# A change to a kernel

A Trainium2 kernel in raw Bass. Each change is traced through the code before it is run; then its result is given, and at the end why.

## The inputs

From the reference program:

~~~python
D_MODEL = 1024
BATCH = 1
SEQ = 256
DEPTH = 2
GRID_W = 64
CTX_LEN = 256
HEAD_DIM = 64
BLOCK = 128
WINDOW = 128
ROPE_BASE = 10000.0
NORM_EPS = 1e-6
NEG_INF = -1e30
N_BRANCH = 4
BRANCH_WIDTH = 256
RW_HEADS = 4
RW_WIDTH = RW_HEADS * HEAD_DIM
RW_DECAY_LORA = 64
RW_AAA_LORA = 64
RW_MV_LORA = 32
RW_GATE_LORA = 128
RW_GN_EPS = 64e-5
SW_HEADS = 4
SW_KV_HEADS = 2
MLA_HEADS = 4
MLA_NOPE = 64
MLA_ROPE = 32
MLA_V = 64
MLA_Q_RANK = 256
MLA_KV_RANK = 128
GA_HEADS = 4
GA_KV_HEADS = 2
D_FF = 3584
N_EXPERTS = 8
TOP_K = 2
D_FF_EXPERT = 3584
MOE_BLOCK = 128
IN_WIDTHS = (4 * RW_WIDTH,
             SW_HEADS * HEAD_DIM, SW_KV_HEADS * HEAD_DIM, SW_KV_HEADS * HEAD_DIM,
             MLA_Q_RANK, MLA_KV_RANK, MLA_ROPE,
             GA_HEADS * HEAD_DIM, GA_KV_HEADS * HEAD_DIM, GA_KV_HEADS * HEAD_DIM,
             N_BRANCH * D_MODEL)
kernel_name = 'hybrid_flow_backbone'
~~~

The reference program's inputs, by name, type and shape:

~~~text
x: float32 [1, 256, 1024]
c: float32 [1, 1024]
ctx: float32 [1, 256, 1024]
c_ctx: float32 [1024]
w_mod: float32 [2, 1024, 6144]
b_mod: float32 [2, 6144]
norm1: float32 [2, 1024]
norm2: float32 [2, 1024]
w_in: float32 [2, 1024, 6560]
w_branch: float32 [2, 4, 256, 1024]
w_out: float32 [2, 1024, 1024]
rw_mu: float32 [2, 2, 1024]
rw_w0: float32 [2, 2, 256]
rw_w1: float32 [2, 2, 256, 64]
rw_w2: float32 [2, 2, 64, 256]
rw_a0: float32 [2, 2, 256]
rw_a1: float32 [2, 2, 256, 64]
rw_a2: float32 [2, 2, 64, 256]
rw_v0: float32 [1, 256]
rw_v1: float32 [1, 256, 32]
rw_v2: float32 [1, 32, 256]
rw_g1: float32 [2, 256, 128]
rw_g2: float32 [2, 128, 256]
rw_k_k: float32 [2, 256]
rw_k_a: float32 [2, 256]
rw_r_k: float32 [2, 256]
rw_ln_w: float32 [2, 256]
rw_ln_b: float32 [2, 256]
sw_sink: float32 [2, 4]
mla_q_norm: float32 [2, 256]
mla_w_uq: float32 [2, 256, 384]
mla_kv_norm: float32 [2, 128]
mla_w_ukv: float32 [2, 128, 512]
ga_q_norm: float32 [2, 64]
ga_k_norm: float32 [2, 64]
ffn_w1: float32 [1, 1024, 3584]
ffn_w3: float32 [1, 1024, 3584]
ffn_w2: float32 [1, 3584, 1024]
moe_router: float32 [1, 1024, 8]
moe_w1: float32 [1, 8, 1024, 3584]
moe_w3: float32 [1, 8, 1024, 3584]
moe_w2: float32 [1, 8, 3584, 1024]
final_norm: float32 [1024]
~~~

## The kernel

This version passes the check below. Parts that the changes do not touch are left out, as marked.

~~~python
import numpy as np
import concourse.bass as bass
from concourse import mybir
from contextlib import ExitStack
P = 128
D = 1024
KD = D // P
CTX = 256
LAT = 256
TOK = CTX + LAT
DEPTH = 2
UW = 2048
# ... lines 13 to 18 left out
HD = 64
# ... lines 20 to 22 left out
PAIRS = FF // UC
SLOTS = 128
MOE_UNITS = 3 * PAIRS
AHEAD = 3
# ... lines 27 to 110 left out
        rows, cols = key
# ... lines 112 to 115 left out
    def tick(self, sem, *step):
        self.count[sem.name] = self.count.get(sem.name, 0) + 1
        self.marks[step] = (sem.name, self.count[sem.name])
        return sem, 1
# ... lines 120 to 125 left out
def backbone(nc, wstream, small, vecs, consts, router, xin, out, known):
# ... lines 127 to 129 left out
    with ctx:
# ... lines 131 to 163 left out
        rs = sb("rs", [P, 4])
        bank = [ctx.enter_context(nc.psum_tensor(f"bank{i}", [P, TOK], F32)) for i in range(8)]
# ... lines 166 to 174 left out
        tick = book.tick
# ... lines 176 to 179 left out
        def T(i, n=1):
            return arena[:, i, :] if n == 1 else arena[:, i:i + n, :]
        def V(name, i=0, n=1):
            return vec[:, VEC[name] + i:VEC[name] + i + n]
        def C(name, n=128, at=0):
            return cn[:, CN[name] + at:CN[name] + at + n]
# ... lines 186 to 260 left out
        def part(name, shape, at):
            return nc.alloc_sbuf_tensor_at(name, shape, F32R, offset=at)
        def tile_at(i):
            return arena_at + 4 * TOK * i
        wh = part("weights_high", [P, 4, HALF], high_at)
        ring_low = part("weights_low", [P, RING, UW], ring_at)
        more = T(25, 12).rearrange("p a b -> p (a b)").rearrange("p (s w) -> p s w", s=MOE_RING - RING)
        more_low = part("more_weights_low", [P, MOE_RING - RING, UW], tile_at(25))
        def split_tiles(name, i, n=KD):
            return part(name, [P, n, TOK], tile_at(i))
        h_low = part("h_low", [P, KD, TOK], hT_at)
        h_parts = {"rwkv": (split_tiles("h_high_rwkv", 28), split_tiles("h_low_rwkv", 36)),
                   "attention": (split_tiles("h_high_attention", 28), split_tiles("h_low_attention", 36)),
                   "gates": (split_tiles("h_high_gates", 8), h_low),
# ... lines 275 to 281 left out
            return (ring[:, s, :], ring_low[:, s, :]) if s < RING else (more[:, s - RING, :], more_low[:, s - RING, :])
        more_high = part("more_weights_high", [P, UW], tile_at(37))
        def moe_high(q):
            a = q % AHEAD
            return more_high[:, :] if a == 2 else wh[:, 2 * a:2 * a + 2, :].rearrange("p a w -> p (a w)")
        def half_at(j):
            u, b = HALVES[j]
            return u, slice(b * HALF, (b + 1) * HALF)
        xh = part("tokens_high", [P, KD, SLOTS], tile_at(8))
        xl = part("tokens_low", [P, KD, SLOTS], tile_at(10))
        gh = part("hidden_high", [P, FT, SLOTS], tile_at(14))
# ... lines 293 to 301 stand in the diff
        def per_pass(s):
            return MOE_UNITS if s is moe_used else book.known.get(("pass", s.name), 1)
        def in_pass(i, *step):
            name, value = book.known.get(step, ("e_products", 1))
            s = by_name[name]
            return s, (i + 1) * per_pass(s) + value
        block = ctx.enter_context(nc.Block())
        @block.sync
        def _(sp):
            sp.dma_start(vec[:], vecs).then_inc(vec_loaded, 16)
            for u in range(RING):
# ... lines 313 to 328 left out
            with sp.Fori(1, EXPERTS * MOE_UNITS // MOE_RING) as i:
                for s in range(MOE_RING):
                    sp.wait_ge(moe_used, MOE_RING * i + (MOE_UNITS + s - MOE_RING + 1))
# ... lines 332 to 334 left out
            def load(first, j, q):
                s = q % MOE_RING
                sp.wait_ge(moe_used, j * MOE_UNITS + ((EXPERTS + 1) * MOE_UNITS + q - MOE_RING + 1))
                sp.dma_start(moe_slot(s)[0], wstream[first + q]).then_inc(moe_loaded[s], 16)
            def first_unit(j):
                e = sp.value_load(over_i[0:1, bass.ds(j + 1, 1)], min_val=0, max_val=EXPERTS - 1)
                return sp.snap(e * MOE_UNITS + DENSE_UNITS)
            first = first_unit(0)
            for q in range(AHEAD):
                load(first, 0, q)
            with sp.If(again > 0):
                with sp.Fori(0, again) as j:
                    first = first_unit(j)
                    for q in range(AHEAD, MOE_UNITS):
                        load(first, j, q)
                    first = first_unit(j + 1)
                    for q in range(AHEAD):
# ... lines 352 to 357 left out
        def _(pe):
            def mm(o, lhsT, rhs, first=True, last=True):
                return nc.tensor.matmul(o, lhsT, rhs, start=first, stop=last)
# ... lines 361 to 375 left out
            def project(o, w, stage, l, cols, width=P):
                high, low = h_parts[stage]
                for k in range(KD):
                    pe.wait_ge(*done("h low", stage, l, k))
                    left = (w[0][:, k * P:k * P + width], w[1][:, k * P:k * P + width])
                    ins = three(o, left, (high[:, k, cols], low[:, k, cols]), k == 0, k == KD - 1)
# ... lines 382 to 391 left out
            def mod_turn(l, m, half, b):
                pe.wait_ge(*done("mod row", l, m))
                for c in range(2):
                    at = (half * 2 + c) * P
                    ins = mm(bank[b][:, UC + 2 * c:UC + 2 * c + 2], T(ROWS)[:, at:at + P], C("sel", 2))
# ... lines 397 to 410 left out
            def mean_square(tag, cols, b=0, some=range(KD)):
                for k in some:
                    pe.wait_ge(*done("square", tag, k))
                    ins = mm(bank[b][:, cols], C("ones"), T(NSQ[tag[0]] + k)[:, cols], k == 0, k == KD - 1)
                if KD - 1 in some:
                    ins.then_inc(*tick(products, "mean square", tag))
            def mean_square_of_sum(tag, cols, b):
                pe.wait_ge(*done("square added", tag, KD - 2))
                mm(bank[b][:, cols], C("ones"), T(NSQ[tag[0]])[:, cols], True, False)
                pe.wait_ge(*done("square", tag, KD - 1))
                mm(bank[b][:, cols], C("ones"), T(NSQ[tag[0]] + KD - 1)[:, cols], False, True)\
                    .then_inc(*tick(products, "mean square", tag))
            def project_two(o, stage, l, *steps):
                halves = [next_half() for _ in range(2)]
                high, low = h_parts[stage]
                for k in range(KD):
                    pe.wait_ge(*done("h low", stage, l, k))
                    at = slice(k * P, (k + 1) * P)
                    for b, (j, *w) in enumerate(halves):
                        ins = three(o[b][:], (w[0][:, at], w[1][:, at]), (high[:, k, :], low[:, k, :]), k == 0, k == KD - 1)
# ... lines 431 to 477 left out
            def kk_sums(l):
                for j in range(2):
                    pe.wait_ge(*done("decay", l, 0, j))
                    pe.wait_ge(*done("kk square", l, j))
                    mm(bank[4 + j][:], C("heads"), T(KDIR_ + j)).then_inc(*tick(products, "kk sum", l, j))
# ... lines 483 to 491 left out
            def turn_v(l):
                pe.wait_ge(*done("v", l, 1))
                for c in range(NCH):
# ... lines 495 to 499 left out
                    if c % 2:
                        ins.then_inc(*tick(products, "v turned", l, c // 2))
# ... lines 502 to 622 left out
            def solve(l, n):
# ... lines 624 to 632 left out
                pe.wait_ge(*done("masked D", l, n))
                pe.wait_ge(*done("C", l, n))
# ... lines 635 to 672 left out
                ins.then_inc(*tick(products, "bk turned", l, n))
# ... lines 674 to 698 left out
            def attention_in(l):
# ... lines 700 to 706 left out
                def head_sum(j):
                    pe.wait_ge(*done("group end", l, 7))
                    mm(bank[4 + j][:, own_cols], C("heads"), T(Y_ + j)[:, own_cols]).then_inc(*tick(products, "y sum", l, j))
# ... lines 710 to 761 left out
                def values(b):
# ... lines 763 to 766 left out
                    high, low = h_parts["attention"]
# ... lines 768 to 817 left out
            def attention(l):
# ... lines 819 to 846 left out
                def head(n):
                    br, q, nk, _, hs = pairs[n]
                    for s in range(2):
                        pe.wait_ge(*done("turned", l, n, s))
# ... lines 851 to 860 left out
                def turn(n):
                    for s in range(2):
                        pe.wait_ge(*done("probs", l, n, s))
                        if n:
                            pe.wait_ge(*done("turned", l, n - 1, s))
                        for b in range(pairs[n][2] // P):
                            ins = nc.tensor.transpose(bank[4 + s][:, b * P:(b + 1) * P],
                                                      T(PB[n % 3 * 2 + s])[:, b * P:(b + 1) * P], C("ident"))
# ... lines 869 to 888 left out
            def gate_product(l, n):
# ... lines 890 to 895 left out
                half_done(project(bank[n % 4][:, cols], w, "gates", l, cols), j, "gate product", l, n)
# ... lines 897 to 992 left out
            for i in range(4):
                for k in range(4):
                    ins = nc.tensor.transpose(bank[2 + i][:, k * P:(k + 1) * P],
                                              hT[:, i % 2 * 4 + k, CTX + i // 2 * P:CTX + (i // 2 + 1) * P], C("ident"))
                ins.then_inc(*tick(products, "tokens turned", i))
            pe.wait_ge(*done("picks"))
            mm(bank[6][:, 0:8], C("tri"), picked[:, 0, :])
            mm(bank[6][:, 8:16], C("ones"), picked[:, 0, :], True, False)
            mm(bank[6][:, 8:16], C("tri"), picked[:, 1, :], False, True)
            mm(bank[6][:, 16:24], C("ones"), picked[:, 0, :], True, False)
            mm(bank[6][:, 16:24], C("ones"), picked[:, 1, :], False, True).then_inc(*tick(products, "ranks"))
            def gather_tokens(b):
                for k in range(4):
                    for t in range(2):
                        ins = mm(bank[b][:, k * P:(k + 1) * P], ftm[:, t, (4 * b + k) * P:(4 * b + k + 1) * P],
                                 pm[:, 0, t, :], t == 0, t == 1)
# ... lines 1009 to 1015 stand in the diff
                    high, low = moe_high(q), moe_slot(q)[1]
                    mm(o, left[0], high[:, cols], first, False)
                    mm(o, left[0], low[:, cols], False, False)
                    return mm(o, left[1], high[:, cols], False, last)
                book.again(moe_used)
                def turn_hidden(p):
                    pe.wait_ge(*in_pass(i, "hidden", p))
                    pe.wait_ge(*(in_pass(i, "hidden low", p - 2) if p >= 2 else in_pass(i - 1, "hidden low", PAIRS - 2 + p)))
                    for c in range(2):
                        ins = nc.tensor.transpose(bank[5 - 3 * (p % 2)][:, c * P:(c + 1) * P],
                                                  ghid[:, p % 2, c * P:(c + 1) * P], C("ident"))
                    ins.then_inc(*tick(e_products, "hidden turned", p))
                def scatter_last(g):
                    if g < 2:
                        pe.wait_ge(*in_pass(i - 1, "y kept", g))
                        pe.wait_ge(*in_pass(i - 1, "gathered low", g))
                    else:
                        pe.wait_ge(*in_pass(i, "added", g - 2))
                    scatter_rows(g).then_inc(*tick(e_products, "scattered", g))
                for p in range(PAIRS):
                    for b in range(2):
                        q = 2 * p + b
                        pe.wait_ge(*(in_pass(i, "low", q) if q >= AHEAD else in_pass(i - 1, "next low", q)))
                        if q == 0:
                            pe.wait_ge(*in_pass(i - 1, "gathered low", 1))
                        if b == 0:
                            pe.wait_ge(*(in_pass(i, "hidden", p - 2) if p >= 2 else in_pass(i - 1, "hidden", PAIRS - 2 + p)))
                        for k in range(4):
                            ins = three(bank[3 + p % 2][:], (xh[:, 4 * b + k, :], xl[:, 4 * b + k, :]),
                                        slice(k * TOK, (k + 1) * TOK), q, b == 0 and k == 0, b == 1 and k == 3)
                        ins.then_inc(*tick(moe_used, "spent", q))
                    if p:
                        turn_hidden(p - 1)
                    if p == 1:
                        for g in range(2):
                            scatter_last(g)
                    if p == 2:
                        for g in range(2, 4):
                            scatter_last(g)
                    if p == 3:
# ... lines 1056 to 1062 stand in the diff
                    pe.wait_ge(*(in_pass(i, "added", 3) if b else in_pass(i, "gates kept")))
                    gather_tokens(b).then_inc(*tick(e_products, "gathered", b))
                for q in range(PAIRS):
                    if q == 0:
                        pe.wait_ge(*in_pass(i - 1, "y kept", 0))
                        pe.wait_ge(*in_pass(i - 1, "y kept", 1))
                        pe.wait_ge(*in_pass(i, "hidden low", PAIRS - 3))
                    if q >= PAIRS - 2:
                        pe.wait_ge(*in_pass(i, "hidden low", q))
                    pe.wait_ge(*in_pass(i, "low", 2 * PAIRS + q))
                    for c in range(2):
                        for n in range(2):
                            ins = three(bank[6 + n][:], (gh[:, 2 * q + c, :], gl[:, 2 * q + c, :]),
                                        slice(c * D + n * 512, c * D + n * 512 + 512), 2 * PAIRS + q,
                                        q == 0 and c == 0, q == PAIRS - 1 and c == 1)
                    ins.then_inc(*tick(moe_used, "spent", 2 * PAIRS + q))
# ... lines 1079 to 1082 left out
            pe.sem_inc(moe_used, MOE_UNITS)
            pe.wait_ge(*done("tokens kept", 3))
            pe.wait_ge(*done("first picked"))
            for b in range(2):
                gather_tokens(b).then_inc(*tick(products, "first gathered", b))
# ... lines 1088 to 1095 left out
            for g in range(4):
                if g >= 2:
                    pe.wait_ge(*done("last added", g - 2))
                else:
                    pe.wait_ge(*in_pass(again + (EXPERTS - 1), "y kept", g))
                    pe.wait_ge(*in_pass(again + (EXPERTS - 1), "gathered low", g))
# ... lines 1102 to 1106 left out
        def _(act):
            act.dma_start(cn[:, 0:FIRST_CN], consts[:, 0:FIRST_CN]).then_inc(const_loaded, 16)
            def f(o, i, func, **kw):
                return nc.scalar.activation(o, i, func, **kw)
            def own():
                act.wait_ge(scalars, book.reached(scalars))
            def root(o, i, scale, eps, *step):
                f(o, i, ACT.Sqrt, scale=scale, bias=eps).then_inc(*tick(scalars, *step))
            def square(tag, k, cols):
                f(T(NSQ[tag[0]] + k)[:, cols], xT[:, k, cols], ACT.Square).then_inc(*tick(scalars, "square", tag, k))
            def rms_root(tag, cols, b):
                act.wait_ge(*done("mean square", tag))
                root(T(NR[tag[0]])[:, cols], bank[b][:, cols], 1.0 / D, V("eps"), "root", tag)
# ... lines 1120 to 1132 left out
            def h_high(stage, l, k, cols):
                high, _ = h_parts[stage]
                f(high[:, k, cols], hT[:, k, cols], ACT.Copy).then_inc(*tick(scalars, "h high", stage, l, k))
            def modulate(l, which, cols_of, stage=None, some=range(KD)):
                for k in some:
# ... lines 1138 to 1140 left out
                    for n, (cols, s) in enumerate(cols_of):
                        ins = f(hT[:, k, cols], hT[:, k, cols], ACT.Identity, scale=gain[:, l, which - 1, k, s:s + 1],
# ... lines 1143 to 1151 left out
            def weights_high(upto):
                while split[0] < upto:
# ... lines 1154 to 1159 left out
                    f(wh[:, j % 4, :], ring[:, u % RING, cols], ACT.Copy).then_inc(*tick(scalars, "weights high", j))
            act.wait_ge(vec_loaded, 16)
            f(csil[:, :, 0:2], V("c", 0, 16).rearrange("p (s k) -> p k s", s=2), ACT.Silu).then_inc(*tick(scalars, "silu c"))
            def mod_row(l, m, half, b):
                act.wait_ge(*done("mod row product", l, m))
                f(T(ROWS)[:, half * UC:(half + 1) * UC], bank[b][:, 0:UC], ACT.Copy).then_inc(*tick(scalars, "mod row", l, m))
# ... lines 1166 to 1191 left out
            for l in range(DEPTH):
# ... lines 1193 to 1198 left out
                def inner():
                    for n, (name, func, dst) in enumerate((("w1", ACT.Tanh, TH_), ("a1", ACT.Copy, AH_),
                                                           ("g1", ACT.Sigmoid, GH_), ("v1", ACT.Copy, VH_))[:3 + l]):
# ... lines 1202 to 1213 left out
                def exps(d, j):
# ... lines 1215 to 1219 left out
                    f(ar_of[d][:, j, :, 0, :], by_chunk(excl[0]), ACT.Exp, scale=excl[1])
                    f(ar_of[d][:, j, :, 1, :], by_chunk(incl[0]), ACT.Exp, scale=incl[1])
                    f(X(d, TMP_, j), X(d, inv[0], j), ACT.Exp, scale=inv[1]).then_inc(*tick(scalars, "exps", l, d, j))
                    if j:
                        f(edec[:, d], half[:, d], ACT.Exp).then_inc(*tick(scalars, "chunk decay", l, d))
                def gates_up():
                    for j in range(2):
                        act.wait_ge(*done("g product", l, j))
                        f(T(G_ + j), bank[6 + j][:], ACT.Copy).then_inc(*tick(scalars, "g", l, j))
# ... lines 1229 to 1232 left out
                for i, t in enumerate(IN_ORDER):
# ... lines 1234 to 1236 left out
                    f(T(RAW[i]), bank[i % 4][:], ACT.Copy).then_inc(*tick(scalars, "f", l, t))
                    f(T(R_ + t), bank[i % 4][:], ACT.Copy, scale=mu0[:, t:t + 1]).then_inc(*tick(scalars, "f0", l, t))
# ... lines 1239 to 1252 left out
                for i in range(2):
                    act.wait_ge(*done("v turned", l, i))
                    f(T(VT_ + i), bank[6 + i][:], ACT.Copy).then_inc(*tick(scalars, "v tokens", l, i))
# ... lines 1256 to 1260 left out
                def copy(o, i, name, n):
                    act.wait_ge(*done(name[1], l, n))
                    f(o, i, ACT.Copy).then_inc(*tick(scalars, name[0], l, n))
# ... lines 1264 to 1267 left out
                def across(n):
# ... lines 1269 to 1273 left out
                    ins.then_inc(*tick(scalars, "C", l, n))
# ... lines 1275 to 1277 left out
                def solve(n):
# ... lines 1279 to 1288 left out
                    act.wait_ge(*done("bk turned", l, n))
# ... lines 1290 to 1293 left out
                    f(bk_of[n % 2], bank[2][:], ACT.Copy).then_inc(*tick(scalars, "bk", l, n))
# ... lines 1295 to 1358 left out
                for h in range(4):
                    act.wait_ge(*done("q up", l, h))
                    f(T(QC + h)[0:96, cols], bank[4 + h][0:96, cols], ACT.Copy).then_inc(*tick(scalars, "q taken", l, h))
                taken(7)
                for h in range(4):
                    act.wait_ge(*done("k up", l, h))
                    f(T(KC + h)[0:HD, :], bank[4 + h][0:HD, :], ACT.Copy).then_inc(*tick(scalars, "k taken", l, h))
# ... lines 1366 to 1370 left out
                for h in range(4):
                    act.wait_ge(*done("roped", l, 4))
                    f(T(KC + h)[HD:96, :], T(KPE)[HD:96, :], ACT.Copy).then_inc(*tick(scalars, "kpe spread", l, h))
                for i in range(2):
                    act.wait_ge(*done("values product", l, i))
                    for n, tile in enumerate((GAV, SWV)):
                        ins = f(T(tile)[:, i * UC:(i + 1) * UC].rearrange("p (b f) -> p b f", b=2),
                                bank[2 + i][:].rearrange("p (b n f) -> p n b f", b=2, n=2)[:, n], ACT.Copy)
                    ins.then_inc(*tick(scalars, "values taken", l, i))
                for i in range(2):
                    act.wait_ge(*done("v up", l, i))
                    f(T(VC + i), bank[6 + i][:], ACT.Copy).then_inc(*tick(scalars, "v taken", l, i))
                pairs, mods = pairs_of(l), ATTENTION_MODS[l]
                scale = [HD ** -0.5, 96 ** -0.5, HD ** -0.5]
                def probs(n):
# ... lines 1386 to 1391 left out
                    for s in range(2):
# ... lines 1393 to 1395 left out
                        f(T(PB[n % 3 * 2 + s])[:, 0:nk], bank[u][:, 0:nk], ACT.Exp, scale=scale[br], bias=nm[:, u:u + 1],
                          accum_out=dn[:, u:u + 1]).then_inc(*tick(scalars, "exp", l, n, s))
                def turned(n):
                    nk = pairs[n][2]
                    for s in range(2):
# ... lines 1401 to 1403 left out
                        f(T(PTB + s)[:, 0:nk], bank[4 + s][:, 0:nk], ACT.Copy).then_inc(*tick(scalars, "turned", l, n, s))
# ... lines 1405 to 1408 left out
                for n in range(steps_of(l)):
                    if mods_at(l, n):
                        row_of(mods_at(l, n)[0])
                    if 2 <= n < len(pairs) + 2:
                        turned(n - 2)
# ... lines 1414 to 1420 left out
                    for k in gate_tiles_of(l, n):
                        if k == 0:
                            act.wait_ge(*done("head", l, len(pairs) // 3 - 1))
                        h_high("gates", l, k, cols)
# ... lines 1425 to 1427 left out
                def y_part(y):
                    act.wait_ge(*(done("branch a", l, y) if y < 2 else done("head out", l, len(pairs) - 1, 1)))
                    f(y_high[y // 4][:, y % 4, cols], T(y)[:, cols], ACT.Copy).then_inc(*tick(scalars, "y high", l, y))
                def m_part(k):
                    act.wait_ge(*done("merged", l, k // 2 * 8 + 6 + k % 2))
                    f(m_high[:, k, cols], T(MT + k)[:, cols], ACT.Copy).then_inc(*tick(scalars, "m high", l, k))
# ... lines 1434 to 1449 left out
                if l == 0:
# ... lines 1451 to 1457 left out
                    for k in range(FT):
# ... lines 1459 to 1462 left out
                        f(hid_high[:, k % 4, :], T(k), ACT.Copy).then_inc(*tick(scalars, "hidden high", l, k))
            for q in range(AHEAD):
                act.wait_ge(moe_loaded[q], 16)
                f(moe_high(q), moe_slot(q)[0], ACT.Copy).then_inc(*tick(scalars, "first high", q))
            for i in range(4):
                act.wait_ge(*done("tokens turned", i))
                f(ftm[:, i // 2, i % 2 * 512:i % 2 * 512 + 512], bank[2 + i][:], ACT.Copy)\
                    .then_inc(*tick(scalars, "tokens kept", i))
            act.wait_ge(*done("top two"))
            f(topd[:], topd[:], ACT.Exp).then_inc(*tick(scalars, "top exp"))
            def expert_pass(i):
                def keep(o, src, after, *name):
                    act.wait_ge(*in_pass(i, *after))
                    f(o, src, ACT.Copy).then_inc(*tick(e_scalars, *name))
                def high(q):
                    act.wait_ge(moe_loaded[q % MOE_RING], i * (16 * MOE_UNITS // MOE_RING) + 16 * (q // MOE_RING + 1))
                    act.wait_ge(*in_pass(i, "spent", q - AHEAD))
                    f(moe_high(q), moe_slot(q)[0], ACT.Copy).then_inc(*tick(e_scalars, "high", q))
                def next_high(q):
                    act.wait_ge(moe_loaded[q], (i + 1) * (16 * MOE_UNITS // MOE_RING) + 16)
                    act.wait_ge(*in_pass(i, "spent", MOE_UNITS - AHEAD + q))
                    f(moe_high(q), moe_slot(q)[0], ACT.Copy).then_inc(*tick(e_scalars, "next high", q))
                def keep_hidden(p):
                    keep(gh[:, 2 * p:2 * p + 2, :],
                         bank[5 - 3 * (p % 2)][:, 0:LAT].rearrange("p (k t) -> p k t", k=2), ("hidden turned", p),
                         "hidden kept", p)
                for p in range(PAIRS):
                    high(2 * p + AHEAD)
                    act.wait_ge(*in_pass(i, "spent", 2 * p + 1))
                    act.wait_ge(*(in_pass(i, "hidden", p - 2) if p >= 2 else in_pass(i - 1, "hidden", PAIRS - 2 + p)))
                    f(gact[:, p % 2, :], bank[3 + p % 2][:, 0:UC], ACT.Silu).then_inc(*tick(e_scalars, "silu", p))
                    high(2 * p + AHEAD + 1)
# ... lines 1495 to 1501 stand in the diff
                for q in range(2 * PAIRS + AHEAD, MOE_UNITS):
                    high(q)
# ... lines 1504 to 1513 stand in the diff
                act.wait_ge(*done("first gathered", b))
                f(xh[:, 4 * b:4 * b + 4, :], bank[b][:].rearrange("p (k t) -> p k t", k=4), ACT.Copy)\
                    .then_inc(*tick(scalars, "first kept", b))
            own()
            act.sem_inc(e_scalars, per_pass(e_scalars))
            with act.Fori(0, EXPERTS) as i:
                expert_pass(i)
            act.wait_ge(*done("over"))
            again = act.value_load(over_i[0:1, 0:1], min_val=0, max_val=3)
            with act.If(again > 0):
                with act.Fori(0, again) as j:
                    book.again(e_scalars)
# ... lines 1526 to 1528 left out
        def _(dve):
# ... lines 1530 to 1537 left out
                ins.then_inc(*tick(vectors, "chain", fresh[0]))
                own()
            def gains(l, which, pair=None):
                first, count = (0, KD) if pair is None else (2 * pair, 2)
                dve.wait_ge(*done("mod", l, (MOD_UNITS - 1 if which else EARLY_MODS - 1) if pair is None else
                                  EARLY_MODS // 2 + pair))
                sc = modT[:, l, 24 * which + 8 + first:24 * which + 8 + first + count, :]
                g = V(("norm1", "norm2")[which], KD * l + first, count).unsqueeze(2).to_broadcast([P, count, 2])
                step(vx.scalar_tensor_tensor(gain[:, l, which, first:first + count], sc, 1.0, g, ALU.add, ALU.mult),
                     "gains", l, which, first // 2)
                if pair is None:
                    for other in range(1, KD // 2):
# ... lines 1550 to 1557 stand in the diff
                early = tag == ("n1", 0)
                if early:
                    gains(0, 0, 0)
                    gains(0, 0, 1)
                for k in range(KD + 4 if stage else KD):
                    if k >= 4 and stage:
                        if early and k in (8, 10):
                            gains(0, 0, k // 2 - 2)
                            if k == 10:
                                weights_low(1)
                        h_low(stage, l, k - 4, slice(0, TOK))
                    if k < KD:
                        step(vx.tensor_tensor(hT[:, k, cols], xT[:, k, cols], T(NR[tag[0]])[:, cols], ALU.mult), "x scaled", tag, k)
            split = [0]
            def weights_low(upto):
                while split[0] < upto:
# ... lines 1574 to 1576 left out
                    dve.wait_ge(*done("weights high", j))
                    step(vx.tensor_tensor(ring_low[:, u % RING, cols], ring[:, u % RING, cols],
                                          wh[:, j % 4, :].bitcast(F32), ALU.subtract), "weights low", j)
            def h_low(stage, l, k, cols):
                high, low = h_parts[stage]
                dve.wait_ge(*done("h high", stage, l, k))
                step(vx.tensor_tensor(low[:, k, cols], hT[:, k, cols], high[:, k, cols].bitcast(F32), ALU.subtract),
# ... lines 1584 to 1640 left out
            def values(l, j):
                if l == 0:
                    step(vx.tensor_copy(vfirst[:, j, :], T(V_ + j)), "v", l, j)
                else:
                    dve.wait_ge(*done("v gate", l, j))
                    chain(vx.tensor_tensor(vfirst[:, j, :], vfirst[:, j, :], T(V_ + j), ALU.subtract))
# ... lines 1647 to 1651 left out
            def running_sums(l, d, j):
# ... lines 1653 to 1655 left out
                for c in range(NCH):
                    cc = slice(c * CH, (c + 1) * CH)
                    ins = vx.tensor_tensor_scan(s[:, cc], C("ones"), w[:, cc], 0.0, ALU.mult, ALU.add)
                chain(ins)
            def centred_sums(l, d, j):
# ... lines 1661 to 1663 left out
                chain(vx.tensor_tensor(q, q, half[:, d, j, :].unsqueeze(2).to_broadcast([P, NCH, CH]), ALU.subtract))
                step(vx.tensor_tensor(w, s, w, ALU.subtract), "sums", l, d, j)
# ... lines 1666 to 1740 left out
            def mask_blocks(l, n):
# ... lines 1742 to 1745 left out
                for p in range(2):
# ... lines 1747 to 1750 left out
                    vx.tensor_tensor(EC[:, 0, own_heads], x[:, 0], mask("far" + low, HD, 2), ALU.mult)                        .then_inc(*tick(vectors, "masked D", l, n))
                dve.wait_ge(*done("masked D", l, n))
# ... lines 1753 to 1875 left out
            def attention(l):
                pairs = pairs_of(l)
                scale = [HD ** -0.5, 96 ** -0.5, HD ** -0.5]
# ... lines 1879 to 1931 left out
            def merge(l):
                cols = slice(lo(l), TOK)
                at = LAYER_START[l]
                for y in range(KD):
                    weights_low(at + GATE_AT + y // 2 + 4)
                    dve.wait_ge(*done("y high", l, y))
                    step(vx.tensor_tensor(y_low[:, y, cols], T(y)[:, cols], y_high[y // 4][:, y % 4, cols].bitcast(F32),
                                          ALU.subtract), "y low", l, y)
                def m_low_part(k):
                    dve.wait_ge(*done("m high", l, k))
                    step(vx.tensor_tensor(m_low[:, k, cols], T(MT + k)[:, cols], m_high[:, k, cols].bitcast(F32),
                                          ALU.subtract), "m low", l, k)
# ... lines 1944 to 1973 left out
            for l in range(DEPTH):
# ... lines 1975 to 1986 left out
                if l == 0:
# ... lines 1988 to 1996 left out
                    for k in range(FT):
                        weights_low(at + DOWN_AT + k + 1)
                        dve.wait_ge(*done("hidden high", l, k))
                        step(vx.tensor_tensor(hid_low[:, k, :], T(k), hid_high[:, k % 4, :].bitcast(F32), ALU.subtract),
# ... lines 2001 to 2011 left out
            for n, pick in enumerate((pick1, pick2)):
                chain(vx.reduce_max(top[:, n, :], logit[:], AX.X))
                chain(vx.tensor_tensor(pick[:], logit[:], top[:, n, :].unsqueeze(2).to_broadcast([P, 2, 8]), ALU.is_equal))
                for t in range(2):
                    ins = vx.tensor_tensor_scan(scan8[:, t, :], C("ones", 8), pick[:, t, :], 0.0, ALU.mult, ALU.add)
# ... lines 2017 to 2020 left out
            step(vx.tensor_tensor(topd[:], top[:, 1, :], top[:, 0, :], ALU.subtract), "top two")
# ... lines 2022 to 2025 left out
            def rest(q):
                raw, low = moe_slot(q)
                return vx.tensor_tensor(low, raw, moe_high(q).bitcast(F32), ALU.subtract)
            def pick_tokens(e):
                for t in range(2):
                    ins = vx.tensor_scalar(pm[:, 0, t, :], C("iota", SLOTS), pass_rank[:, t, bass.ds(e, 1)], None,
                                           ALU.is_equal)
                return ins
            dve.wait_ge(*done("first high", 0))
# ... lines 2035 to 2037 left out
            chain(vx.tensor_scalar(rank8[:], rank8[:], 1.0, None, ALU.subtract))
            chain(vx.tensor_copy(pass_rank[:, :, 0:EXPERTS], rank8[:]))
            step(pick_tokens(0), "first picked")
            for q in range(1, AHEAD):
                dve.wait_ge(*done("first high", q))
                rest(q)
            for b in range(2):
                dve.wait_ge(*done("first kept", b))
                step(vx.tensor_tensor(xl[:, 4 * b:4 * b + 4, :], bank[b][:].rearrange("p (k t) -> p k t", k=4),
                                      xh[:, 4 * b:4 * b + 4, :].bitcast(F32), ALU.subtract), "first low", b)
            own()
            dve.sem_inc(e_vectors, per_pass(e_vectors))
# ... lines 2050 to 2058 left out
            chain(vx.tensor_tensor_scan(over[:, 1, :], C("ones", 8), over[:, 0, :], 0.0, ALU.mult, ALU.add))
            chain(vx.tensor_copy(over_f[:, 0:1], over[:, 1, 7:8]))
            for j in range(PASSES - EXPERTS):
# ... lines 2062 to 2067 left out
                chain(vx.tensor_scalar(pass_rank[:, :, EXPERTS + j], pass_rank[:, :, EXPERTS + j], float(SLOTS), None,
                                       ALU.subtract))
                chain(vx.tensor_tensor(over[:, 2, :], over[:, 2, :], C("lane8", 8), ALU.mult))
# ... lines 2071 to 2075 left out
            def expert_pass(i):
                dve.wait_ge(*in_pass(i - 1, "gates turned"))
                for t in range(2):
                    ins = vx.tensor_scalar(pm[:, 1, t, :], C("iota", SLOTS), pass_rank[:, t, bass.ds(i, 1)],
                                           pass_gate[:, t, bass.ds(i, 1)], ALU.is_equal, ALU.mult)
                ins.then_inc(*tick(e_vectors, "gates picked"))
                def low(q):
                    dve.wait_ge(*in_pass(i, "high", q))
                    rest(q).then_inc(*tick(e_vectors, "low", q))
                def add_last(g):
                    dve.wait_ge(*in_pass(i, "scattered", g))
                    add_rows(g).then_inc(*tick(e_vectors, "added", g))
                def hidden_low(p):
                    dve.wait_ge(*in_pass(i, "hidden kept", p))
                    vx.tensor_tensor(gl[:, 2 * p:2 * p + 2, :],
                                     bank[5 - 3 * (p % 2)][:, 0:LAT].rearrange("p (k t) -> p k t", k=2),
                                     gh[:, 2 * p:2 * p + 2, :].bitcast(F32), ALU.subtract)\
                        .then_inc(*tick(e_vectors, "hidden low", p))
                for p in range(PAIRS):
                    low(2 * p + AHEAD)
                    dve.wait_ge(*in_pass(i, "silu", p))
                    if p >= 2:
                        dve.wait_ge(*in_pass(i, "hidden turned", p - 2))
                    vx.tensor_tensor(ghid[:, p % 2, :], gact[:, p % 2, :], bank[3 + p % 2][:, UC:2 * UC], ALU.mult)\
                        .then_inc(*tick(e_vectors, "hidden", p))
                    low(2 * p + AHEAD + 1)
                    if p:
                        hidden_low(p - 1)
                    if p in (1, 2):
# ... lines 2105 to 2111 stand in the diff
                    vx.tensor_tensor(xl[:, 4 * b:4 * b + 4, :], bank[b][:].rearrange("p (k t) -> p k t", k=4),
                                     xh[:, 4 * b:4 * b + 4, :].bitcast(F32), ALU.subtract)\
                        .then_inc(*tick(e_vectors, "gathered low", b))
                for q in range(2 * PAIRS + AHEAD, MOE_UNITS):
                    low(q)
# ... lines 2117 to 2128 stand in the diff
                expert_pass(i)
            again = dve.value_load(over_i[0:1, 0:1], min_val=0, max_val=3)
            with dve.If(again > 0):
                with dve.Fori(0, again) as j:
                    book.again(e_vectors)
                    expert_pass(j + EXPERTS)
            for g in range(4):
                dve.wait_ge(*done("last scattered", g))
                step(add_rows(g), "last added", g)
                own()
                for t in (2 * g, 2 * g + 1):
# ... lines 2140 to 2147 left out
def layouts(x, ctx, c, c_ctx, w_mod, b_mod, norm1, norm2, w_in, w_branch, w_out, rw_mu, rw_w0, rw_w1, rw_w2,
# ... lines 2149 to 2180 left out
    def merge(l):
        gates = w_in[l].reshape(KD, P, -1)[:, :, 2464:]
        wb = w_branch[l].reshape(KD, P, D)
        for cp in range(4):
            for i in range(4):
                put(gates[:, :, i * D + cp * UC:i * D + (cp + 1) * UC])
            put(wb[:, :, cp * UC:(cp + 1) * UC])
        by_columns(w_out[l])
    def by_rows(m):
        nonlocal n
        for a in range(0, m.shape[0], 2 * P):
            stream[n].reshape(P, 2, D)[:] = m[a:a + 2 * P].reshape(2, P, D).transpose(1, 0, 2)
            n += 1
    def modulation(l, m):
        side_by_side(w_mod[l].reshape(KD, P, 6 * D)[:, :, m * UC:(m + 1) * UC])
# ... lines 2196 to 2210 left out
    e = stream[n:].reshape(EXPERTS, MOE_UNITS, P, UW)
    for i in range(EXPERTS):
# ... lines 2213 to 2215 left out
        e[i, 2 * PAIRS:].reshape(PAIRS, P, 2, D)[:] = moe_w2[0, i].reshape(PAIRS, 2, P, D).transpose(0, 2, 1, 3)
# ... lines 2217 to 2250 left out
def constants():
# ... lines 2252 to 2255 left out
    put("ident", (row == col) * 1.0)
    put("ones", np.ones((P, P)))
# ... lines 2258 to 2267 left out
    def angles(rot):
        r = np.repeat(np.arange(LAT // 64, dtype=np.float32), 64)
        q = np.tile(np.arange(64, dtype=np.float32), LAT // 64)
# ... lines 2271 to 2284 left out
    put("cos96", np.concatenate([np.ones((HD, LAT)), np.tile(np.cos(a), (2, 1))]))
    put("sin96", np.concatenate([np.zeros((HD, LAT)), np.tile(np.sin(a), (2, 1))]))
# ... lines 2287 to 2289 left out
    q = np.arange(LAT)[:, None]
# ... lines 2291 to 2312 left out
~~~

## The check

Each version is built for the chip and then run in the instruction-level simulator with its race detector on. The run must end, and the outputs must be finite and agree with the reference within bounds. A version can fail by a data race, a semaphore race, a deadlock, NaN or inf, wrong values, a read of memory that it has not written, or a refusal by the build. The simulator fills memory that was never written with NaN and refuses most reads of bytes that still belong to an earlier tile.

## Change 1, to the kernel above

~~~diff
--- before.py
+++ after.py
@@ -293,9 +293,11 @@
         gl = part("hidden_low", [P, FT, SLOTS], hT_at)
         gact = T(12).rearrange("p (a f) -> p a f", a=2)
         ghid = T(13).rearrange("p (a f) -> p a f", a=2)
-        ys = T(21, 2).rearrange("p a b -> p (a b)")
+        ys = part("y_rows_high", [P, D], tile_at(21))
+        yl = part("y_rows_low", [P, D], tile_at(41))
+        slot_gate = rs[:, 0:1]
         pm = T(23).rearrange("p (g t s) -> p g t s", g=2, t=2)
-        ptg = T(24)[:, 0:LAT]
+        ptg = part("slot_rows", [P, LAT], tile_at(24))
         e_products, e_scalars, e_vectors = sem("e_products"), sem("e_scalars"), sem("e_vectors")
         moe_used = sem("moe_used")
         by_name.update({s.name: s for s in (e_products, e_scalars, e_vectors, moe_used)})
@@ -1009,7 +1011,9 @@
                 return ins
             def scatter_rows(g):
                 for c in range(2):
-                    ins = mm(bank[g % 2][:, c * LAT:(c + 1) * LAT], ys[:, (2 * g + c) * P:(2 * g + c + 1) * P], ptg)
+                    cols = slice((2 * g + c) * P, (2 * g + c + 1) * P)
+                    mm(bank[g % 2][:, c * LAT:(c + 1) * LAT], ys[:, cols], ptg[:, :], True, False)
+                    ins = mm(bank[g % 2][:, c * LAT:(c + 1) * LAT], yl[:, cols], ptg[:, :], False, True)
                 return ins
             def expert_pass(i):
                 def three(o, left, cols, q, first, last):
@@ -1056,7 +1060,9 @@
                         pe.wait_ge(*in_pass(i, "gates picked"))
                         pe.wait_ge(*in_pass(i, "added", 2))
                         for t in range(2):
-                            ins = nc.tensor.transpose(bank[0][:, t * P:(t + 1) * P], pm[:, 1, t, :], C("ident"))
+                            mm(bank[0][:, LAT:LAT + 2], pm[:, 1, t, :], C("ones", 2), t == 0, t == 1)
+                        for t in range(2):
+                            ins = nc.tensor.transpose(bank[0][:, t * P:(t + 1) * P], pm[:, 0, t, :], C("ident"))
                         ins.then_inc(*tick(e_products, "gates turned"))
                 pe.wait_ge(*in_pass(i, "tokens picked"))
                 for b in range(2):
@@ -1495,7 +1501,9 @@
                     if p:
                         keep_hidden(p - 1)
                     if p == 3:
-                        keep(ptg, bank[0][:, 0:LAT], ("gates turned",), "gates kept")
+                        act.wait_ge(*in_pass(i, "gates turned"))
+                        f(slot_gate, bank[0][:, LAT:LAT + 1], ACT.Copy)
+                        keep(ptg[:, :], bank[0][:, 0:LAT], ("gates turned",), "gates kept")
                 for b in range(2):
                     keep(xh[:, 4 * b:4 * b + 4, :], bank[b][:].rearrange("p (k t) -> p k t", k=4), ("gathered", b),
                          "gathered kept", b)
@@ -1504,10 +1512,12 @@
                     if q == 2 * PAIRS + AHEAD:
                         keep_hidden(PAIRS - 1)
                 for q in range(AHEAD):
-                    if q == AHEAD - 1:
-                        keep(ys[:, 0:512], bank[6][:], ("spent", MOE_UNITS - 1), "y kept", 0)
                     next_high(q)
-                act.wait_ge(*in_pass(i, "next high", AHEAD - 1))
+                act.wait_ge(*in_pass(i, "gates kept"))
+                for n in range(2):
+                    f(ys[:, n * 512:(n + 1) * 512], bank[6 + n][:], ACT.Copy, scale=slot_gate)\
+                        .then_inc(*tick(e_scalars, "y high", n))
+                act.wait_ge(*in_pass(i, "y high", 1))
                 f(es[:, 3:4], V("eps"), ACT.Copy)
                 book.known_next[("pass", e_scalars.name)] = book.reached(e_scalars)
             for b in range(2):
@@ -1550,8 +1560,9 @@
                         book.same(("gains", l, which, 0), ("gains", l, which, other))
             def scale_x(tag, cols, l=None, stage=None):
                 if tag == ("n2", 1):
-                    vx.memset(ys[:], 0.0)
-                    vx.memset(ptg, 0.0)
+                    vx.memset(ys[:, :].bitcast(F32), 0.0)
+                    vx.memset(yl[:, :].bitcast(F32), 0.0)
+                    vx.memset(ptg[:, :].bitcast(F32), 0.0)
                     chain(vx.memset(acc[:], 0.0))
                 dve.wait_ge(*done("root", tag))
                 chain(vx.reciprocal(T(NR[tag[0]])[:, cols], T(NR[tag[0]])[:, cols]))
@@ -2105,7 +2116,7 @@
                         add_last(2 * p - 2)
                         add_last(2 * p - 1)
                     if p == 5:
-                        dve.wait_ge(*in_pass(i - 1, "gathered", 1))
+                        dve.wait_ge(*in_pass(i, "gates turned"))
                         pick_tokens(i + 1).then_inc(*tick(e_vectors, "tokens picked"))
                 for b in range(2):
                     dve.wait_ge(*in_pass(i, "gathered kept", b))
@@ -2117,12 +2128,14 @@
                     if q == 2 * PAIRS + AHEAD:
                         hidden_low(PAIRS - 1)
                 for q in range(AHEAD):
-                    if q == AHEAD - 1:
-                        dve.wait_ge(*in_pass(i, "spent", MOE_UNITS - 1))
-                        vx.tensor_copy(ys[:, 512:1024], bank[7][:]).then_inc(*tick(e_vectors, "y kept", 1))
                     dve.wait_ge(*in_pass(i, "next high", q))
                     rest(q).then_inc(*tick(e_vectors, "next low", q))
-                dve.wait_ge(*in_pass(i, "next low", AHEAD - 1))
+                for n in range(2):
+                    dve.wait_ge(*in_pass(i, "y high", n))
+                    half_of = slice(n * 512, (n + 1) * 512)
+                    vx.scalar_tensor_tensor(yl[:, half_of], bank[6 + n][:], slot_gate, ys[:, half_of].bitcast(F32),
+                                            ALU.mult, ALU.subtract).then_inc(*tick(e_vectors, "y kept", n))
+                dve.wait_ge(*in_pass(i, "y kept", 1))
                 vx.memset(mx[:, 3:4], 0.0)
                 book.known_next[("pass", e_vectors.name)] = book.reached(e_vectors)
             with dve.Fori(0, EXPERTS) as i:
~~~

### Trace

1. The diff, hunk by hunk.
- Hunk 1: `ys` becomes a float32r part at tile 21, [P, 1024]. `yl` is a new part at tile 41, `slot_gate = rs[:, 0:1]`, and `ptg` becomes a part at tile 24.
- Hunk 2: `scatter_rows` issues two matmuls per column block (`ys`, then `yl`) into `bank[g % 2]`.
- Hunk 3: at `p == 3` the PE adds two matmuls into `bank[0][:, 256:258]` and transposes `pm[:, 0]` instead of `pm[:, 1]`.
- Hunk 4: ACT copies `bank[0][:, 256:257]` into `slot_gate` before "gates kept".
- Hunk 5: ACT drops "y kept" 0 and writes both halves of `ys` from banks 6 and 7, ticking "y high".
- Hunk 6: memsets of `ys`, `yl`, `ptg` through float32 views.
- Hunk 7: `pick_tokens(i + 1)` waits on "gates turned" of pass i instead of "gathered" 1 of pass i-1.
- Hunk 8: DVE writes `yl` from banks 6 and 7 and ticks "y kept" 0 and 1.

2. Constants. FF = 3584 and UC = 256 would give PAIRS = 14, which disagrees with the code. `e[i, 2 * PAIRS:].reshape(PAIRS, P, 2, D)` takes `moe_w2[0, i].reshape(PAIRS, 2, P, D)`, and 3584 rows / 256 = 14, so PAIRS = 14 holds if the expert width is 3584. That gives MOE_UNITS = 42, AHEAD = 3. The definitions of FF and UC are left out. The orderings below hold for any PAIRS of at least 6.

3. Hunk 5, the removed block. The deleted line is `keep(ys[:, 0:512], bank[6][:], ("spent", MOE_UNITS - 1), "y kept", 0)`. Inside `keep`, `act.wait_ge(*in_pass(i, *after))` waited for "spent" 41, the tick on the last down-projection matmul. That wait goes with it. Does another ACT wait cover "spent" 41 before the new reads of banks 6 and 7?
- `next_high(q)` waits `in_pass(i, "spent", MOE_UNITS - AHEAD + q)`.
- q = 0 gives 39, q = 1 gives 40, q = 2 gives 41.
So `next_high(2)` waits on "spent" 41, and it precedes the new `f(ys..., bank[6 + n])` on the ACT queue. The tick sits on the last matmul of unit 41 (`c == 1`, `n == 1`, bank 7). The Trainium skill, TensorE: Matmul & The Clock Gate, states that matmuls start and end in program order, so bank 6 is complete as well. The wait on "spent" 41 covers both reads.

4. `slot_gate`, write and reads.
- ACT writes it at `p == 3` with no tick. The following `keep` ticks "gates kept".
- `act.wait_ge(*in_pass(i, "gates kept"))` stands before the scale read. This waits on the later instruction on the same strict-FIFO queue.
- DVE reads it after "y high" n, which follows that wait.
- Overwrite in pass i+1: does DVE's read in pass i finish first? ACT waits "gates turned" of i+1. The PE issues that after `scatter_last(0)` and `scatter_last(1)`, which wait `in_pass(i - 1, "y kept", g)`, that is both DVE reads of pass i.
- ACT's own reads end at `act.wait_ge(*in_pass(i, "y high", 1))`.
The first write precedes the first read in pass 0. Other users of `rs` are left out.

5. Banks 6 and 7 between ACT, DVE and PE. ACT reads bank 6 and ticks "y high" 0; DVE then reads bank 6 while ACT reads bank 7, a different bank. DVE reads bank 7 after "y high" 1. The PE rewrites both at `q == 0` of the next pass after "y kept" 0 and 1, now DVE ticks that follow the ACT reads. No two engines meet in one bank.

6. Hunk 3, bank 0. The group in columns 256:258 starts at `t == 0` and closes at `t == 1` before the transposes begin. The Trainium skill, PSUM — Partial Sum Buffer, states that a first matmul clears written-bits and not data, so the gate sum survives the transposes into columns 0:256. Shapes: `pm[:, 1, t, :]` is [128 tokens, 128 slots], `C("ones", 2)` is [128, 2], output [128 slots, 2]. Prior reads of bank 0: "added" 2 is waited just above. Later write: `gather_tokens(0)` waits "gates kept", which follows both ACT reads of bank 0.

7. `pm[:, 0]` as the transpose source. In pass i it must hold the picks of pass i. `pick_tokens(i)` wrote it in pass i-1 at `p == 5`, and the PE waited "tokens picked" there. For pass 0, "first picked" was waited. The overwrite by `pick_tokens(i + 1)` now waits "gates turned" of pass i, ticked on the last transpose. The removed wait on "gathered" 1 of pass i-1 is implied, since those matmuls precede the transposes in program order. Can DVE at `p == 5` stall the PE at `p == 3`? The PE needs "gates picked", "added" up to 2, "low" up to 7, "hidden low" 0 and "hidden" up to 2, all issued by DVE at `p <= 2`, so no cycle forms.

8. `pm[:, 1]` is now read by the two new matmuls. DVE rewrites it in pass i+1 after `in_pass(i - 1, "gates turned")`, which follows them.

9. `ys` and `yl` overwrite against the scatter reads. Pass i scatters the rows of pass i-1 at `p == 1, 2`. ACT rewrites `ys` after "spent" 41 of pass i, later in PE order. DVE rewrites `yl` after "y high". For `ptg`, ACT writes after "gates turned" at `p == 3`, after the scatters. All three writes are ordered by those waits.

10. Values. Before: scatter of y by one-hot times gate. After: rows scaled by the slot gate, split into `ys` (float32r) and `yl = bank * gate - ys`, scattered by the plain one-hot, which is exact. Each slot holds at most one token, so the column sum is its gate, and empty slots get 0. Pass 0 scatters the memset zeros.

11. Placement and first writes. `yl` takes 4096 bytes per partition, tiles 41 and 42. `more_high` at tile 37 with UW = 2048 covers 37 to 40. `h_low_attention` at tile 36 with 8 tiles reaches 43, so the arena contains 41 and 42. The memset at ("n2", 1) writes `yl` under its own name before pass 0 reads it. Earlier, tiles 41 and 42 belong to `h_low` of the attention stage of layer 1, which is spent before the second norm. Whether `ftm`, `acc` or the norm tiles `NSQ`, `NR` lie in 41 and 42 is left out.

12. Operand legality. The scatter matmuls have float32r on both sides and a 256-column output within one bank. The DVE `scalar_tensor_tensor` has one PSUM tensor input, one SBUF input and an SBUF pointer scalar, all from partition 0. The memsets write float32 into float32r parts that a float32r matmul later reads; the Trainium skill does not say whether the build accepts this producer.

13. Pass counts. ACT loses one tick and gains two, DVE gains one. `per_pass` reads `book.known[("pass", ...)]`, set from `book.reached` at the end of each pass, so the counts follow. The final waits, "y high" 1 and "y kept" 1, are the last ticks of their engines and replace the waits on "next high" 2 and "next low" 2.

14. Weighing. No printed line yields a certain fault. The riskiest new access is ACT's read of banks 6 and 7 after the deleted wait, closed by the "spent" 41 wait in `next_high(2)`. The open points are the float32 memsets into float32r parts, which could draw a build refusal, and the unseen occupants of tiles 41 and 42. The forecast is a pass.

Verdict before the run: it passes the check (chance of passing: 62 in 100).

### Result

The version passed the check.

## Why change 1 passed

A near version read memory that it had not written, or went out of bounds:

~~~text
RuntimeError: Attempt to read data for sbuf tensor y_rows_high_72 (id: 70) accessed memory that's potentially conflicting with
  - arena (line 132, 
~~~

From that version to this one:

~~~diff
--- before.py
+++ after.py
@@ -294,5 +294,4 @@
         gact = T(12).rearrange("p (a f) -> p a f", a=2)
         ghid = T(13).rearrange("p (a f) -> p a f", a=2)
-        ys_at, yl_at, pt_at = T(21, 2), T(41, 2), T(24)[:, 0:LAT]
         ys = part("y_rows_high", [P, D], tile_at(21))
         yl = part("y_rows_low", [P, D], tile_at(41))
@@ -1562,7 +1561,7 @@
             def scale_x(tag, cols, l=None, stage=None):
                 if tag == ("n2", 1):
-                    vx.memset(ys_at, 0.0)
-                    vx.memset(yl_at, 0.0)
-                    vx.memset(pt_at, 0.0)
+                    vx.memset(ys[:, :].bitcast(F32), 0.0)
+                    vx.memset(yl[:, :].bitcast(F32), 0.0)
+                    vx.memset(ptg[:, :].bitcast(F32), 0.0)
                     chain(vx.memset(acc[:], 0.0))
                 dve.wait_ge(*done("root", tag))
~~~

The change turns `ys`, `yl` and `ptg` into tensors of their own (`part(...)`) laid over arena tiles 21–22, 41–42 and 24. The weakest place is pass 0: `scatter_last(0)` at `p == 1` reads all three before ScalarE has written `ys` ("y high", end of the pass) or `ptg` (`p == 3`). The only earlier writers under those names are the memsets at `tag == ("n2", 1)`.

The deciding rule is the simulator's, seen in the message: most reads are refused while the bytes were last written under another tensor's name. The near version zeroed `ys_at`, `yl_at` and `pt_at`, which are `T(...)` views of `arena`. The zeros were at the right addresses, but they belonged to `arena`, so the read of `y_rows_high_72` was refused as conflicting with it. The reader is likely the first matmul of `scatter_rows`; the message names no instruction.

This version writes `vx.memset(ys[:, :].bitcast(F32), 0.0)`, and likewise `yl` and `ptg`, through the parts themselves. Before the change, `ys` and `ptg` were arena views, so writer and reader shared a name.

The other risk, the deleted wait on "spent" `MOE_UNITS - 1`, is covered by `next_high(2)`, which waits on `MOE_UNITS - AHEAD + 2`, the same tick. Behaviour on a chip: not run.

The trace in hindsight. Step 3 (the surviving "spent" wait) and step 11 (memset "under its own name") decided it, though step 11 checked that for `yl` only; the near version failed on `ys`.

Step 2 is false where it says that PAIRS = 14 "disagrees with the code": 3584 / 256 = 14 agrees, as its own next sentence finds. Step 13's "ACT loses one tick and gains two, DVE gains one" is right.

Steps 2, 4 and 11 rested on left-out lines (FF, UC, other users of `rs`, occupants of tiles 41–42). The result settles, for the build and simulator, that float32 memsets into float32r parts are accepted and that tiles 41–42 hold nothing conflicting.

To carry over. When a change re-declares an arena view as a separately named tensor at the same address, find each such tensor's first read, here the pass-0 scatter of the previous pass's rows, and check that the initialising write goes through the new name.
